# A change to a kernel

A Trainium2 kernel in Tile for eight cores. Each change is traced through the code before it is run; then its result is given, and at the end why.

## The inputs

From the reference program:

~~~python
D_MODEL = 2048
BATCH = 1
SEQ = 256
DEPTH = 1
CHUNK = 64
PLE_DIM = 256
ATT_HEAD_DIM = 64
ATT_HEADS = D_MODEL // ATT_HEAD_DIM
ATT_KV_HEADS = ATT_HEADS // 8
WINDOW = 128
WIN_CHUNKS = WINDOW // CHUNK
ROPE_THETA = 10000.0
ATT_WIDTH = ATT_HEADS * ATT_HEAD_DIM
ATT_KV_WIDTH = ATT_KV_HEADS * ATT_HEAD_DIM
DN_KEY_DIM = 128
DN_VAL_DIM = 128
DN_HEADS = D_MODEL // DN_VAL_DIM
DN_QK_WIDTH = DN_HEADS * DN_KEY_DIM
DN_V_WIDTH = DN_HEADS * DN_VAL_DIM
DN_CONV_CH = 2 * DN_QK_WIDTH + DN_V_WIDTH
CONV_WIDTH = 4
D_FF = ((8 * D_MODEL + 3 * 256 - 1) // (3 * 256)) * 256
IN_SPLITS = (ATT_WIDTH, ATT_KV_WIDTH, ATT_KV_WIDTH, DN_QK_WIDTH, DN_QK_WIDTH, DN_V_WIDTH,
             DN_V_WIDTH, DN_HEADS, DN_HEADS, D_MODEL, D_MODEL)
IN_IS_VALUE = (False, False, True, False, False, True, False, False, False, False, False)
IN_WIDTH = sum(IN_SPLITS)
LN_EPS = 1e-5
RMS_EPS = 1e-6
L2_EPS = 1e-6
DEEPNORM_ALPHA = (2.0 * DEPTH) ** 0.25
~~~

## The kernel

This version passes the check below. Parts that the changes do not touch are left out, as marked.

~~~python
from contextlib import ExitStack
import ml_dtypes
import numpy as np
import concourse.bass as bass
from concourse import mybir
F32 = mybir.dt.float32
BF = mybir.dt.bfloat16
ALU = mybir.AluOpType
AF = mybir.ActivationFunctionType
AX = mybir.AxisListType
ALPHA = 2.0**0.25
C8 = ("core_a", "core_b", "hbm")
AQ, AK, AV, DQ, DK, DV, DZ, DB, DA, GA, GB = (
# ... lines 14 to 31 left out
CB = {}
def _consts():
    bf = ml_dtypes.bfloat16
    parts = []
    def put(name, a):
        a = np.asarray(a, np.float32)
        full = np.zeros((128, a.shape[1]), np.float32)
        if a.shape[0] == 64:
            a = np.concatenate([a, a], axis=0)
        full[: a.shape[0]] = a
        CB[name] = (sum(p.shape[1] for p in parts), a.shape[0], a.shape[1])
        parts.append(full)
    perm = np.zeros((128, 128))
    for m in range(128):
        if m % 64 < 32:
            perm[m + 32, m] = -1.0
# ... lines 48 to 53 stand in the diff
        m = ((i[:, None] // b) % 2 == 0) & (i[None, :] // b == i[:, None] // b + 1)
        put("mask%d" % b, m)
    d = np.arange(128) % 32
    ang = np.arange(256, dtype=np.float32)[None, :] * (
        np.float32(10000.0) ** (-d.astype(np.float32) / 32.0))[:, None]
    put("cos", np.cos(ang))
    put("sin", np.sin(ang))
    ahi = np.float32(bf(2 * ALPHA))
    alo = np.float32(2 * ALPHA) - ahi
    put("ahi", np.eye(128) * ahi)
    put("alo", np.eye(128) * alo)
    cb = np.concatenate(parts, axis=1).astype(bf)
    u = (i[:, None] <= i[None, :]).astype(np.float32)
    ls = (i[:, None] > i[None, :]).astype(np.float32)
    cf = np.concatenate([u, ls, np.ones((64, 128), np.float32)], axis=1)
    e32 = np.zeros((128, 32), np.float32)
    e32[:32] = np.eye(32)
    cf = np.concatenate([np.concatenate([cf, cf], axis=0), e32], axis=1)
    i2 = np.concatenate([np.eye(64), np.eye(64)], axis=0)
    ci = np.concatenate([np.eye(128), np.ones((128, 128)), i2], axis=1).astype(bf)
    return cb, cf, ci
def kernel(tc, ins, outs):
    with ExitStack() as es:
        _kernel(tc, ins, outs, es)
def _kernel(tc, ins, outs, es_):
    nc = tc.nc
    pid = nc.partition_id()
# ... lines 81 to 84 left out
    x = ins["x"][0]
    w_in = ins["w_in"][0]
    b_in = ins["b_in"]
    out = outs[0][0]
    V, A, P, PE = nc.vector, nc.scalar, nc.gpsimd, nc.tensor
    def bc(ap, shape):
        return ap.to_broadcast(shape)
    enter = es_.enter_context
    wp = enter(tc.sbuf_pool(name="w", bufs=1))
    gp = enter(tc.sbuf_pool(name="g", bufs=1))
    sp = enter(tc.sbuf_pool(name="s", bufs=1))
    pp = enter(tc.psum_pool(name="ps", bufs=1))
    def PS(shape, dt=F32, tag="a"):
        return pp.tile(shape, dt, name="ps" + tag, tag=tag, bufs={"c": 4, "f": 2, "a": 2}[tag])
    def S(shape, dt, name):
        return sp.tile(shape, dt, name=name)
    bA = gp.tile([128, 4096], BF, name="bA")
    G = gp.tile([128, 12288], BF, name="G")
    st_g = gp.tile([8, 2, 512], BF, name="st_g")
    fs_g = gp.tile([128, 2, 8, 2], F32, name="fs_g")
# ... lines 105 to 118 stand in the diff
            v = v.bitcast(F32)
        return v.rearrange("p (a b) -> p a b", a=a)
    def scratch2(i):
        return G[:, 4096 + i * 256:4096 + (i + 1) * 256].rearrange("p (a b) -> p a b", a=4)
    si = iter(cc.sems)
    def gather(dst, src, pat="R p f -> S p R f"):
        sem = next(si)
        inc = cc.remote_dma_broadcast_einops(dst, src, remote_sem=sem, repeat=pat)
        cc.wait_inc(sem, inc, acquire=[dst])
    ep_ctx = tc.sbuf_pool(name="early", bufs=1)
    ea_ = ep_ctx.__enter__()
    def E(shape, dt, name, tag=None, bufs=None):
        kw = {} if tag is None else dict(tag=tag, bufs=bufs or 1)
        return ea_.tile(shape, dt, name=name, **kw)
    ci = S([128, 320], BF, "ci")
    A.dma_start(out=ci[:], in_=ci_d[:, :])
    cb = S([128, cb_np.shape[1]], BF, "cb")
    cf = S([128, 288], F32, "cf")
    nc.scalar.preload_act_table_set("natural_log_exp_and_others")
    wft = wp.tile([128, 16, 2, 256], BF, name="wft")
    xr = x.rearrange("(t p) c -> p t c", p=128)
    xsl = []
    for q in range(4):
        xs = wft[:, 2 * q:2 * q + 2].rearrange("p a z b -> p (a z b)").rearrange("p (t c) -> p t c", t=2)
        nc.sync.dma_start(out=xs, in_=xr[:, :, q * 512:(q + 1) * 512])
        xsl.append(xs)
    def C(name):
        o, p, n = CB[name]
        return cb[:p, o:o + n]
    o256 = pid * 256
# ... lines 149 to 155 stand in the diff
    bbias = S([32, 1], BF, "bbias")
    A.dma_start(out=bbias[:], in_=b_in[0, DB:DB + 32].rearrange("(p o) -> p o", o=1), allow_slow_non_contiguous=True)
    alog = S([128, 2], BF, "alog")
    A.dma_start(out=alog[:], in_=ins["dn_a_log"][:, :].to_broadcast([128, 2]))
    dtb = S([128, 2], BF, "dtb")
    A.dma_start(out=dtb[:], in_=ins["dn_dt_bias"][:, :].to_broadcast([128, 2]))
    A.dma_start(out=cf[:], in_=cf_d[:, :])
    half = S([128, 4], F32, "half")
    P.memset(half[:], 0.5)
    nhalf = S([128, 2], F32, "nhalf")
    P.memset(nhalf[:], -0.5)
    xc = E([128, 6, 260], BF, "xc")
    P.memset(xc[:, :, 0:3], 0.0)
    qbd = E([128, 2, 4, 2, 64], BF, "qbd")
    P.memset(qbd[:], 0.0)
    eps2 = S([128, 2], F32, "eps2")
    P.memset(eps2[:, 0:1], 4e-6 * 4e-6 * 128)
    ident, ones, idd = ci[:, 0:128], ci[:, 128:256], ci[:, 256:320]
    U, Ls, ones_f = cf[:, 0:64], cf[:, 64:128], cf[:, 128:256]
    xT = E([128, 16, 256], BF, "xT")
    for q in range(4):
        tp = PS([128, 4, 256], BF, "c")
        for k in range(4):
            for t in range(2):
                PE.transpose(tp[:, k, t * 128:(t + 1) * 128], xsl[q][:, t, k * 128:(k + 1) * 128], ident)
        V.tensor_copy(xT[:, q * 4:q * 4 + 2, :], tp[:, 0:2])
        A.copy(xT[:, q * 4 + 2:q * 4 + 4, :], tp[:, 2:4])
    def wtile(cols, name):
        return wp.tile([128, 16, cols], BF, name=name, tag="w8", bufs=9)
    def wload(t, src, c0, n, pieces=1):
        r = src.rearrange("(k p) c -> p k c", p=128)
        st = 16 // pieces
        for i in range(pieces):
            nc.sync.dma_start(out=t[:, i * st:(i + 1) * st, c0:c0 + n], in_=r[:, i * st:(i + 1) * st, :])
    def wcols(base, n, mul=None):
        off = base + (o256 if mul is None else mul)
# ... lines 192 to 199 stand in the diff
    wdq = wtile(256, "wdq")
# ... lines 201 to 215 stand in the diff
    nc.sync.dma_start(out=rows2[24:40, :], in_=ins["ln_mix_b"][0].rearrange("(k c) -> k c", c=128))
    nc.sync.dma_start(out=rows2[40:42, :], in_=ins["ln_mix_g"][0, bass.ds(o256, 256)].rearrange("(j c) -> j c", j=2))
    nc.sync.dma_start(out=rows2[42:44, :], in_=ins["ln_mix_b"][0, bass.ds(o256, 256)].rearrange("(j c) -> j c", j=2))
    sink = S([128, 2], BF, "sink")
    for hh in range(2):
        nc.sync.dma_start(
            out=sink[hh * 64:(hh + 1) * 64, :],
            in_=ins["att_sinks"][0, :].rearrange("(j h) -> h j", h=2)[hh:hh + 1, :].to_broadcast([64, 2]),
            allow_slow_non_contiguous=True)
    wga = wtile(256, "wga")
# ... lines 226 to 233 stand in the diff
    wload(wbrd, ins["w_br_dn"][0], 0, 256)
    wpp = wp.tile([128, 2, 256], BF, name="wpp")
    nc.sync.dma_start(out=wpp[:], in_=ins["w_ple_proj"][0].rearrange("(k p) c -> p k c", p=128))
    pls = E([128, 2, 256], BF, "pls")
    nc.sync.dma_start(out=pls[:], in_=ins["p"][0, 0].rearrange("(t p) c -> p t c", p=128))
    bpg = S([1, 256], BF, "bpg")
    nc.sync.dma_start(out=bpg[:], in_=ins["b_ple_gate"][:, :])
    lng = S([128, 256], BF, "lng")
    lnb = S([128, 256], BF, "lnb")
    nc.sync.dma_start(out=lng[:], in_=ins["ln_ffn_g"][:, :].to_broadcast([128, 256]))
    nc.sync.dma_start(out=lnb[:], in_=ins["ln_ffn_b"][:, :].to_broadcast([128, 256]))
    wout = wtile(256, "wout")
    wload(wout, ins["w_out"][0], 0, 256)
    wfg, wfu = ins["w_ffn_gate"][0], ins["w_ffn_up"][0]
    wg01 = wtile(256, "wg01")
    wload(wg01, wfg[:, 0:256], 0, 256)
    wu01 = wtile(256, "wu01")
# ... lines 251 to 257 stand in the diff
    wload(wu23, wfu[:, 256:512], 0, 256)
    wpg = wtile(256, "wpg")
    wload(wpg, ins["w_ple_gate"][0], 0, 256)
    pr1 = S([128, 32], F32, "pr1")
    tp = PS([128, 32], BF)
    PE.transpose(tp[:], rows1[:], ident[0:32, 0:32])
    V.tensor_copy(pr1[:], tp[:])
    def projF(w, pair):
        ps = PS([128, 2, 256], tag="f")
        for j in range(pair):
            for k in range(16):
                PE.matmul(ps[:, j, :], lhsT=w[:, k, j * 128:(j + 1) * 128], rhs=xT[:, k, :],
                          start=(k == 0), stop=(k == 15))
        return ps
    def ba_stage():
        bat = PS([32, 256])
        for k in range(16):
            PE.matmul(bat[:], lhsT=wba[:, k, :], rhs=xT[:, k, :], start=(k == 0), stop=(k == 15))
        A.activation(ba[:], bat[:], AF.Identity, bias=bbf[:])
# ... lines 277 to 280 left out
        for z in (1, 0):
            for h in range(2):
                V.tensor_copy(bal[hp[h], z], bap[hp[h], :, bass.ds(pid * 2 + (h + 16 * z), 1)].rearrange("p c o -> p (c o)"))
    hp = (slice(0, 64), slice(64, 128))
# ... lines 285 to 287 left out
    bal = E([128, 2, 4], F32, "bal")
    sm = E([128, 16, 4], F32, "sm")
    def M(i):
        return sm[:, i, :]
    def MB(i, n):
        return bc(sm[:, i, :].unsqueeze(2), [128, 4, n])
    ck = E([128, 2, 256], BF, "ck")
    cv = E([128, 2, 256], BF, "cv")
    cq = E([128, 2, 256], BF, "cq")
    def conv_stage(w, seg, dst):
        diag = E([128, 8, 128], BF, "diag", "diag", 2)
        for j in range(2):
            for t in range(4):
                r = 8 + 6 * t + 2 * seg + j
                V.tensor_scalar(out=diag[:, j * 4 + t, :], in0=ident, scalar1=pr1[:, r:r + 1], scalar2=None, op0=ALU.mult)
        ps = projF(w, 2)
        for j in range(2):
            A.activation(xc[:, seg * 2 + j, 3:259], ps[:, j, :], AF.Identity, bias=pr1[:, seg * 2 + j:seg * 2 + j + 1])
        cp = PS([128, 2, 256])
        for j in range(2):
            for t in range(4):
                PE.matmul(cp[:, j, :], lhsT=diag[:, j * 4 + t, :], rhs=xc[:, seg * 2 + j, t:t + 256], start=(t == 0), stop=(t == 3))
# ... lines 310 to 316 stand in the diff
        V.tensor_copy(adx[hp[h], 1:2], dtb[hp[h], h:h + 1])
    ea = E([128, 1], F32, "ea")
    A.activation(ea[:], adx[:, 0:1], AF.Exp)
    ba_stage()
    V.tensor_scalar(out=M(0), in0=bal[:, 1], scalar1=adx[:, 1:2], scalar2=None, op0=ALU.add)
    A.activation(M(1), M(0), AF.Abs)
    A.activation(M(2), M(1), AF.Exp, scale=-1.0)
    ln_i = A.activation(M(3), M(2), AF.Ln, bias=1.0)
# ... lines 325 to 331 stand in the diff
    P.tensor_tensor(out=gS, in0=bc(Ls.unsqueeze(1), [128, 4, 64]), in1=gb_, op=ALU.mult)
    P.tensor_tensor(out=gU, in0=bc(U.unsqueeze(1), [128, 4, 64]), in1=gb_, op=ALU.mult)
    ep = PS([128, 4, 64], tag="c")
    gp3 = PS([128, 16], tag="c")
    for h in range(2):
# ... lines 337 to 342 left out
    P.memset(gz[:], 0.0)
    for h in range(2):
        P.tensor_copy(gz[hp[h], h, :], g[hp[h]])
    PE.matmul(gp3[:, 8:16], lhsT=ones_f, rhs=gz[:].rearrange("p a b -> p (a b)"), start=True, stop=True)
    D = E([128, 4, 64], F32, "D")
    A.activation(D[:], ep[:], AF.Exp)
    eg = E([128, 16], F32, "eg")
    A.activation(eg[:], gp3[:], AF.Exp)
    dch = eg[:, 8:16]
    sq = E([128, 2, 256], BF, "sq")
    A.activation(sq[:], ck[:], AF.Square)
    ssk = PS([128, 4])
    for h in range(2):
        for c in range(4):
            PE.matmul(ssk[hp[h], c:c + 1], lhsT=sq[:, h, c * 64:(c + 1) * 64], rhs=ones[:, 0:1], start=True, stop=True)
    V.tensor_scalar(out=M(7), in0=ssk[:], scalar1=4e-6, scalar2=None, op0=ALU.add)
    V.reciprocal(M(8), M(7))
    V.tensor_scalar(out=M(9), in0=M(6), scalar1=1.0, scalar2=0.5, op0=ALU.add, op1=ALU.mult)
    V.tensor_tensor(out=M(10), in0=M(9), in1=M(8), op=ALU.mult)
    V.tensor_tensor(out=D[:], in0=D[:], in1=MB(10, 64), op=ALU.mult)
    gk = PS([128, 4, 64], tag="c")
    for h in range(2):
        for c in range(4):
            cs = slice(c * 64, (c + 1) * 64)
            PE.matmul(gk[hp[h], c, :], lhsT=ck[:, h, cs], rhs=ck[:, h, cs], start=True, stop=True)
    N = E([128, 4, 64], BF, "N", "NP", 1)
    V.tensor_tensor(out=N[:], in0=gk[:], in1=D[:], op=ALU.mult)
    Nb = {}
    for n_, b in enumerate((1, 2, 4, 8, 16, 32)):
        Nb[b] = scratch2(n_)
        (V if b <= 2 else P).tensor_tensor(out=Nb[b], in0=N[:], in1=bc(C("mask%d" % b).unsqueeze(1), [128, 4, 64]), op=ALU.mult)
# ... lines 374 to 380 left out
    V.tensor_tensor(out=X_[:], in0=bc(idd.unsqueeze(1), [128, 4, 64]), in1=Nb[1], op=ALU.subtract)
# ... lines 382 to 384 left out
    A.copy(T_[:], tps[:])
    for b in (2, 4, 8, 16, 32):
# ... lines 387 to 389 left out
        A.copy(Z[:], zp[:])
# ... lines 391 to 398 left out
        V.tensor_tensor(out=X2[:], in0=X_[:], in1=xp[:], op=ALU.subtract)
        X_, T_ = X2, T2
    def tokT(src, dst):
        tpp = PS([128, 4, 128])
        for h in range(2):
            for c in range(4):
                PE.matmul(tpp[hp[h], c, :], lhsT=src[:, h, c * 64:(c + 1) * 64], rhs=ident, start=True, stop=True)
        A.copy(dst, tpp[:])
    V.tensor_scalar(out=M(11), in0=M(7), scalar1=0.25, scalar2=None, op0=ALU.mult)
    V.tensor_tensor(out=M(13), in0=M(10), in1=eg[:, 4:8], op=ALU.mult)
    kT = scratch(2, BF, 128, 4)
    tokT(ck, kT)
    kd = E([128, 4, 128], BF, "kd")
    kTe = scratch(4, BF, 128, 4)
    P.tensor_tensor(out=kTe, in0=kT, in1=bc(eg[:, 0:4].unsqueeze(2), [128, 4, 128]), op=ALU.mult)
    P.tensor_tensor(out=M(12), in0=M(11), in1=half[:], op=ALU.pow)
    P.tensor_tensor(out=kd[:], in0=kT, in1=MB(13, 128), op=ALU.mult)
    P.tensor_tensor(out=D[:], in0=D[:], in1=bc(U.unsqueeze(1), [128, 4, 64]), op=ALU.mult)
# ... lines 417 to 420 left out
    P.tensor_tensor(out=vTs, in0=vT, in1=MB(12, 128), op=ALU.mult)
# ... lines 422 to 430 left out
    for h in range(2):
        for c in range(4):
            cs = slice(c * 64, (c + 1) * 64)
            PE.matmul(kq[hp[h], c, :], lhsT=ck[:, h, cs], rhs=cq[:, h, cs], start=True, stop=True)
    PT = E([128, 4, 64], BF, "PT", "NP", 1)
    V.tensor_tensor(out=PT[:], in0=kq[:], in1=D[:], op=ALU.mult)
    qd = E([128, 2, 4, 64], BF, "qd")
    P.tensor_tensor(out=qd[:].rearrange("p h c t -> p (h c) t"), in0=cq[:].rearrange("p h (c t) -> p (h c) t", c=4), in1=egr[:], op=ALU.mult)
# ... lines 439 to 455 left out
    for h in range(2):
        V.tensor_copy(Sb[:, 0, h, :], s1[h][:, 0, :])
        A.copy(Mt[:, h:4:2, :], s1[h][:, 1:3, :])
# ... lines 459 to 462 left out
    A.copy(Sf[:, 0, :], s1[0][:, 0, :])
    A.copy(Sf[:, 1, :], s1[1][:, 0, :])
    for h in range(2):
        V.scalar_tensor_tensor(out=Sb[:, 1, h, :], in0=Sf[:, h, :], scalar=dch[:, h * 4 + 1:h * 4 + 2], in1=sps[h][:], op0=ALU.mult, op1=ALU.add)
    for h in range(2):
        V.scalar_tensor_tensor(out=Sf[:, h, :], in0=Sf[:, h, :], scalar=dch[:, h * 4 + 1:h * 4 + 2], in1=sps[h][:], op0=ALU.mult, op1=ALU.add)
    qp = [PS([128, 3, 64]) for _ in range(2)]
    for h in range(2):
        for c in (1, 2, 3):
            PE.matmul(qp[h][:, c - 1, :], lhsT=nw[hp[h], c, :], rhs=PT[hp[h], c, :], start=True, stop=True)
        V.tensor_tensor(out=Qe[:, h:6:2, :], in0=qp[h][:], in1=qd[:, h, 1:4, :], op=ALU.add)
# ... lines 474 to 477 left out
    for h in range(2):
        V.scalar_tensor_tensor(out=Sb[:, 2, h, :], in0=Sf[:, h, :], scalar=dch[:, h * 4 + 2:h * 4 + 3], in1=sps2[h][:], op0=ALU.mult, op1=ALU.add)
    pr2 = S([128, 44], F32, "pr2")
    tp = PS([128, 44], BF)
    PE.transpose(tp[:], rows2[:], ident[0:44, 0:44])
    V.tensor_copy(pr2[:], tp[:])
    def flat(t):
        return t[:].rearrange("p a b -> p (a b)")
    zbb = S([128, 4], F32, "zbb")
    V.tensor_scalar(out=zbb[:, 0:2], in0=pr1[:, 6:8], scalar1=0.5, scalar2=None, op0=ALU.mult)
    V.tensor_scalar(out=zbb[:, 2:4], in0=pr1[:, 6:8], scalar1=pr2[:, 7:8], scalar2=None, op0=ALU.mult)
    zps = projF(wdz, 2)
    zb = E([128, 2, 256], F32, "zb", "f2", 2)
    zt = E([128, 2, 256], F32, "zt", "th", 1)
    for j in range(2):
        A.activation(zt[:, j, :], zps[:, j, :], AF.Tanh, scale=0.5, bias=zbb[:, j:j + 1])
        zb_i = A.activation(zb[:, j, :], zps[:, j, :], AF.Identity, scale=pr2[:, 7:8], bias=zbb[:, 2 + j:3 + j])
    zg = E([128, 2, 256], F32, "zg")
    V.scalar_tensor_tensor(out=zg[:], in0=zt[:], scalar=1.0, in1=zb[:], op0=ALU.add, op1=ALU.mult)
    with tc.issue_after(zb_i.ins):
        lnexp_i = A.preload_act_table_set("natural_log_exp_and_others")
    mine_dn = [S([128, 2, 128], BF, "mine_dn%d" % i) for i in range(2)]
    for hf in range(2):
        ts = slice(hf * 128, hf * 128 + 128)
        osq = E([128, 2, 128], BF, "osq", "osq", 2)
        ops = [PS([128, 128], tag="c") for _ in range(2)]
        for h in range(2):
            for c in (2 * hf, 2 * hf + 1):
# ... lines 506 to 509 left out
            A.activation(osq[:, h], ops[h][:], AF.Square, scale=float(np.sqrt(4.0 / 128)))
        rp = PS([128, 2, 128])
        PE.matmul(rp[:], lhsT=ones, rhs=osq[:], start=True, stop=False)
        PE.matmul(rp[:], lhsT=ones, rhs=sqq[:, :, ts], start=False, stop=True)
        rs = E([128, 2, 128], F32, "rs", "rs", 1)
        with tc.issue_after(lnexp_i.ins):
            A.activation(rs[:], rp[:], AF.Ln, bias=eps2[:, 0:1])
            dn_i = A.activation(rs[:], rs[:], AF.Exp, scale=-0.5)
        V.tensor_tensor(out=rs[:], in0=rs[:], in1=zg[:, :, ts], op=ALU.mult)
# ... lines 519 to 557 stand in the diff
            PE.matmul(scp[:, c, 0:n], lhsT=qbd[:, j, c].rearrange("p a b -> p (a b)"), rhs=kr[:, k0:k0 + n], start=True, stop=True)
        mx = E([128, 4], F32, "mx%d" % j)
        V.tensor_reduce(out=mx[:, 1:4], in_=scp[:, 1:4, :], axis=AX.X, op=ALU.max)
        V.tensor_reduce(out=mx[:, 0:1], in_=scp[:, 0, 0:64], axis=AX.X, op=ALU.max)
        nm = E([128, 4], F32, "nm%d" % j)
        V.tensor_scalar(out=nm[:], in0=mx[:], scalar1=0.125, scalar2=sinkf[:, j:j + 1], op0=ALU.mult, op1=ALU.max)
        V.tensor_scalar(out=nm[:], in0=nm[:], scalar1=-1.0, scalar2=None, op0=ALU.mult)
        es = E([128, 4, 128], F32, "es", "f2", 2)
        sume = E([128, 4], F32, "sume%d" % j)
        for c in range(4):
            n = 64 if c == 0 else 128
            A.activation(es[:, c, 0:n], scp[:, c, 0:n], AF.Exp, scale=0.125, bias=nm[:, c:c + 1], accum_out=sume[:, c:c + 1])
        esk = E([128, 4], F32, "esk%d" % j)
# ... lines 571 to 587 stand in the diff
                PE.matmul(op_[hh * 64:hh * 64 + 64, j, c * 64:(c + 1) * 64], lhsT=vw[0:n, max(0, c - 1), :],
                          rhs=pT[0:n, c, hh * 64:hh * 64 + 64], start=True, stop=True)
    V.tensor_copy(mine_att[:], op_[:])
    gather(bA_att, flat(mine_att))
    gts = []
    hb = S([128, 4], F32, "hb")
    V.tensor_scalar(out=hb[:], in0=pr2[:, 3:7], scalar1=0.5, scalar2=None, op0=ALU.mult)
    for gi, w in enumerate((wga, wgb)):
        gps = projF(w, 2)
        gt = S([128, 2, 256], F32, "gt%d" % gi)
        for j in range(2):
# ... lines 599 to 612 stand in the diff
    for t in range(2):
        for k in range(2):
            PE.matmul(plp[:, t, :], lhsT=plT[:, k, t * 128:(t + 1) * 128], rhs=wpp[:, k, :], start=(k == 0), stop=(k == 1))
    ppj = S([128, 2, 256], F32, "ppj")
    A.copy(ppj[:], plp[:])
    ep_ctx.__exit__(None, None, None)
    lt_ = enter(tc.sbuf_pool(name="late", bufs=1, reuse_waits="tile"))
    def L(shape, dt, name, tag=None, bufs=None):
        kw = {} if tag is None else dict(tag=tag, bufs=bufs or 1)
# ... lines 622 to 665 stand in the diff
        stp = PS([1, 256])
        for j in range(2):
            PE.matmul(stp[:, 0:128], lhsT=ones[:, 0:1], rhs=zm[:, hf, j], start=(j == 0), stop=(j == 1))
        for j in range(2):
            PE.matmul(stp[:, 128:256], lhsT=ones[:, 0:1], rhs=zsq[:, j], start=(j == 0), stop=(j == 1))
        sth = L([1, 512], BF, "sth", "sth", 2)
        V.tensor_copy(sth[:, 0:256], stp[:])
        V.tensor_tensor(out=sth[:, 256:512], in0=stp[:], in1=sth[:, 0:256], op=ALU.subtract)
        gather(st_g[:, hf], sth[:], "R p f -> S (R p) f")
    def ln_stage(hf):
        rep = PS([128, 2, 128])
        inv = C("inv")
        PE.matmul(rep[:].rearrange("p a b -> p (a b)"), lhsT=inv, rhs=st_g[:, hf, 0:256], start=True, stop=False)
        i_ = PE.matmul(rep[:].rearrange("p a b -> p (a b)"), lhsT=inv, rhs=st_g[:, hf, 256:512], start=False, stop=True)
        msq = L([128, 128], F32, "msq", "msq", 2)
# ... lines 681 to 693 stand in the diff
    z_stage(0)
    st_stage(0)
    z_stage(1)
    rep0_i, _ = ln_stage(0)
    with tc.issue_after(rep0_i.ins):
        st_stage(1)
    def norm(dst, src, hf, grow, brow):
        def jv(t):
            return t[:].unsqueeze(1).to_broadcast([128, 2, 128])
# ... lines 703 to 712 stand in the diff
    wdr = ins["w_ffn_down"][0].rearrange("(r f) c -> r f c", r=8)
    wd4h = wp.tile([128, 2, 8, 256], BF, name="wd4h", tag="w8", bufs=9)
    wdl = []
# ... lines 716 to 725 stand in the diff
    def pair_out(v, dst):
        v4 = v.rearrange("p (t z) f -> p t z f", t=2)
        th = L([128, 2, 128], F32, "fth", "fth", 2)
        A.activation(th[:], v4[:, :, 0, :], AF.Tanh, scale=0.5)
        s_ = L([128, 2, 128], F32, "fs", "fs", 2)
        V.scalar_tensor_tensor(out=s_[:], in0=th[:], scalar=1.0, in1=v4[:, :, 0, :], op0=ALU.add, op1=ALU.mult)
        V.tensor_tensor(out=dst.rearrange("p (a b) -> p a b", a=2), in0=s_[:], in1=v4[:, :, 1, :], op=ALU.mult)
    def last_out(v, dst):
        ub = L([64, 128], F32, "ub", "ub", 2)
        A.copy(ub[:], v[64:128, 2, :])
        g2 = v[:, 0:3:2, :]
        th = L([128, 2, 128], F32, "fth", "fth", 2)
        A.activation(th[:], g2, AF.Tanh, scale=0.5)
        s_ = L([128, 2, 128], F32, "fs", "fs", 2)
        V.scalar_tensor_tensor(out=s_[:], in0=th[:], scalar=1.0, in1=g2, op0=ALU.add, op1=ALU.mult)
        V.tensor_tensor(out=dst[:, 0:128], in0=s_[:, 0, :], in1=v[:, 1, :], op=ALU.mult)
        V.tensor_tensor(out=dst[0:64, 128:256], in0=s_[0:64, 1, :], in1=ub[:], op=ALU.mult)
# ... lines 743 to 747 left out
    def ffn_mm(bank, grp, n, k, hf):
        if grp < 2:
            p0, m_, w, c0, slot = groups[grp][n]
            lhsT = w[:, k, c0:c0 + m_]
        else:
            lhsT = wft[:, k, n, 64:192] if n < 2 else wft[:, k].rearrange("p z c -> p (z c)")[:, 192:320]
        PE.matmul(bank[:, n, :], lhsT=lhsT, rhs=hT[:, k, hf * 128:(hf + 1) * 128],
                  start=(n == 0 and k == 0), stop=(k == 15), skip_group_check=True)
    banks = [PS([128, 4, 128], tag="c") for _ in range(3)]
    def h0(ks):
        for k in ks:
            for grp in range(3):
                for n in range(len(groups[grp])):
                    ffn_mm(banks[grp], grp, n, k, 0)
    h0(range(4))
# ... lines 763 to 769 stand in the diff
    pair_out(banks[1][:], mact[0][:, 256:512])
    last_out(banks[2][:], mact[0][:, 512:768])
    gather(act0, mact[0][:])
    for grp in range(3):
        bank = PS([128, 4, 128], tag="f" if grp < 2 else "c")
        for n in range(len(groups[grp])):
# ... lines 776 to 792 stand in the diff
            for nm_ in ("ahi", "alo"):
                PE.matmul(dps[:, j * 128:(j + 1) * 128], lhsT=ho[:, j, t * 128:(t + 1) * 128], rhs=C(nm_),
                          start=first, stop=False, skip_group_check=True)
                first = False
# ... lines 797 to 803 stand in the diff
                    parts.append((a_[0:64], wd4h[0:64, 1, r, :]))
        for n, (a_, w_) in enumerate(parts):
            PE.matmul(dps[:], lhsT=a_, rhs=w_, start=False, stop=(n == len(parts) - 1), skip_group_check=True)
        with (tc.issue_after(last_v.ins) if t else ExitStack()):
# ... lines 808 to 814 stand in the diff
        tot = L([128, 2], F32, "tot%d" % t)
# ... lines 816 to 827 stand in the diff
~~~

## The check

Each version is built for the chip and then run in the instruction-level simulator with its race detector on. The run must end, and the outputs must be finite and agree with the reference within bounds. A version can fail by a data race, a semaphore race, a deadlock, NaN or inf, wrong values, a read of memory that it has not written, or a refusal by the build. The simulator fills memory that was never written with NaN and refuses most reads of bytes that still belong to an earlier tile. Tile gives a tile its slot at its first write; tiles of one tag take their slots in the order in which the code first writes them, while other ready work may be reordered; a deadlock over slots is found when the kernel is built.

## Change 1, to the kernel above

~~~diff
--- before.py
+++ after.py
@@ -48,6 +48,8 @@
         else:
             perm[m - 32, m] = 1.0
     put("perm", perm)
+    put("dupi", np.concatenate([np.eye(64), np.eye(64)], axis=1))
+    put("dupp", np.concatenate([perm[:64, :64], perm[:64, :64]], axis=1))
     put("inv", np.full((8, 128), 1.0 / 2048))
     i = np.arange(64)
     for b in (1, 2, 4, 8, 16, 32):
@@ -105,14 +107,15 @@
     cc = enter(tc.collective(
         replica_groups=[list(range(8))],
         shared_outs=[bA[:], G[:], st_g[:], fs_g[:]],
-        sems=17,
+        sems=18,
     ))
     bA_att = bA[:].rearrange("p (r f) -> p r f", r=8)
     bA_h = bA[:].rearrange("p (a r f) -> p a r f", a=2, r=8)
     dnb = G[:, 0:4096].rearrange("p (a r f) -> p a r f", a=2, r=8)
     merb = G[:, 4096:8192].rearrange("p (a r f) -> p a r f", a=2, r=8)
-    act0 = G[:, 0:6144].rearrange("p (r f) -> p r f", r=8)
-    act1 = G[:, 6144:12288].rearrange("p (i r f) -> p i r f", i=3, r=8)
+    zb_g = (dnb[:, 0], bA_h[:, 0])
+    act0 = G[:, 2048:8192].rearrange("p (r f) -> p r f", r=8)
+    act1 = [G[:, o:o + 2048].rearrange("p (r f) -> p r f", r=8) for o in (8192, 10240)] + [bA_h[:, 1]]
     def scratch(i, dt, parts, a):
         v = G[0:parts, 8192 + i * 512:8192 + (i + 1) * 512]
         if dt == F32:
@@ -149,7 +152,6 @@
     kvo = (pid // 2) * 64
     rows1 = S([32, 128], BF, "rows1")
     rows2 = S([44, 128], BF, "rows2")
-    barow = S([1, 96], BF, "barow")
     A.dma_start(out=rows1[0:8, :], in_=b_in[0, DQ:DB].rearrange("(s c) -> s c", s=4)[:, bass.ds(o256, 256)].rearrange("s (j c) -> s j c", j=2))
     A.dma_start(out=rows1[8:32, :],
                 in_=ins["dn_conv_w"][0].rearrange("t (s c) -> (t s) c", s=3)[:, bass.ds(o256, 256)].rearrange("a (j c) -> a j c", j=2))
@@ -192,8 +194,8 @@
         return w_in[:, bass.ds(off, n)]
     wba = wp.tile([128, 16, 32], BF, name="wba")
     wdk = wtile(256, "wdk")
+    wload(wba, w_in[:, DB:DB + 32], 0, 32, 1)
     wload(wdk, wcols(DK, 256), 0, 256, 2)
-    wload(wba, w_in[:, DB:DB + 32], 0, 32, 1)
     wdv = wtile(256, "wdv")
     wload(wdv, wcols(DV, 256), 0, 256, 2)
     nc.sync.dma_start(out=cb[:], in_=cb_d[:, :])
@@ -201,15 +203,14 @@
     wload(wdq, wcols(DQ, 256), 0, 256, 2)
     waq = wtile(256, "waq")
     wload(waq, wcols(AQ, 256), 0, 256)
-    wkv = wp.tile([128, 16, 192], BF, name="wkv", tag="w6", bufs=1)
+    wkv = wp.tile([128, 16, 128], BF, name="wkv")
     wload(wkv, wcols(AK, 64, kvo), 0, 64)
-    wload(wkv, wcols(AV, 64, kvo), 128, 64)
+    wload(wkv, wcols(AV, 64, kvo), 64, 64)
     wdz = wtile(256, "wdz")
     wload(wdz, wcols(DZ, 256), 0, 256)
     nc.sync.dma_start(out=rows2[0:2, :], in_=b_in[0, bass.ds(o256 + AQ, 256)].rearrange("(j c) -> j c", j=2))
-    for hh in range(2):
-        nc.sync.dma_start(out=rows2[2:3, hh * 64:(hh + 1) * 64], in_=b_in[:, bass.ds(kvo + AK, 64)])
-    nc.sync.dma_start(out=barow[:, 32:96], in_=b_in[:, bass.ds(kvo + AV, 64)])
+    nc.sync.dma_start(out=rows2[2:3, 0:64], in_=b_in[:, bass.ds(kvo + AK, 64)])
+    nc.sync.dma_start(out=rows2[2:3, 64:128], in_=b_in[:, bass.ds(kvo + AV, 64)])
     nc.sync.dma_start(out=rows2[3:7, :], in_=b_in[0, GA:GA + 4096].rearrange("(s c) -> s c", s=2)[:, bass.ds(o256, 256)].rearrange("s (j c) -> s j c", j=2))
     nc.sync.dma_start(out=rows2[7:8, :], in_=ins["dn_norm_g"][:, :])
     nc.sync.dma_start(out=rows2[8:24, :], in_=ins["ln_mix_g"][0].rearrange("(k c) -> k c", c=128))
@@ -226,8 +227,6 @@
     wload(wga, wcols(GA, 256), 0, 256)
     wgb = wtile(256, "wgb")
     wload(wgb, wcols(GB, 256), 0, 256)
-    xo = E([128, 2, 256], BF, "xo")
-    nc.sync.dma_start(out=xo[:], in_=x[:, bass.ds(o256, 256)].rearrange("(t p) c -> p t c", p=128))
     wbra = wtile(256, "wbra")
     wload(wbra, ins["w_br_att"][0], 0, 256)
     wbrd = wtile(256, "wbrd")
@@ -251,7 +250,6 @@
     wload(wu01, wfu[:, 0:256], 0, 256)
     wload(wft[:, :, 0], wfg[:, 448:704], 0, 256)
     wload(wft[:, :, 1], wfu[:, 448:704], 0, 256)
-    P.tensor_copy(wft[:, :, 1, 0:64], wft[:, :, 1, 192:256])
     wg23 = wtile(256, "wg23")
     wload(wg23, wfg[:, 256:512], 0, 256)
     wu23 = wtile(256, "wu23")
@@ -310,7 +308,6 @@
         th = E([128, 2, 256], F32, "th", "th", 1)
         A.activation(th[:], cp[:], AF.Tanh, scale=0.5)
         V.scalar_tensor_tensor(out=dst[:], in0=th[:], scalar=1.0, in1=cp[:], op0=ALU.add, op1=ALU.mult)
-    conv_stage(wdk, 1, ck)
     adx = E([128, 2], F32, "adx")
     for h in range(2):
         V.tensor_copy(adx[hp[h], 0:1], alog[hp[h], h:h + 1])
@@ -325,7 +322,9 @@
     V.scalar_tensor_tensor(out=M(4), in0=M(0), scalar=0.0, in1=M(3), op0=ALU.max, op1=ALU.add)
     V.tensor_scalar(out=M(5), in0=M(4), scalar1=ea[:], scalar2=-1.0, op0=ALU.mult, op1=ALU.mult)
     g = M(5)
-    A.activation(M(6), bal[:, 0], AF.Tanh, scale=0.5)
+    with tc.issue_after(ln_i.ins):
+        A.activation(M(6), bal[:, 0], AF.Tanh, scale=0.5)
+    conv_stage(wdk, 1, ck)
     gS = scratch(0, F32, 128, 4)
     gU = scratch(1, F32, 128, 4)
     gb_ = bc(g.unsqueeze(2), [128, 4, 64])
@@ -519,39 +518,44 @@
         for h in range(2):
             V.tensor_tensor(out=mine_dn[hf][:, h], in0=rs[:, h], in1=ops[h][:], op=ALU.mult)
         gather(dnb[:, hf], mine_dn[hf][:].rearrange("p a b -> p (a b)"))
-    P.tensor_copy(wkv[:, :, 64:128], wkv[:, :, 0:64])
     psq = projF(waq, 2)
-    qs = E([128, 3, 256], BF, "qs")
+    qs = E([128, 2, 256], BF, "qs")
     for j in range(2):
         A.activation(qs[:, j, :], psq[:, j, :], AF.Identity, bias=pr2[:, j:j + 1])
-    psk = projF(wkv, 1)
-    A.activation(qs[:, 2, :], psk[:, 0, :], AF.Identity, bias=pr2[:, 2:3])
-    vps = PS([128, 3, 64])
+    pskv = PS([128, 256], tag="f")
+    for k in range(16):
+        PE.matmul(pskv[:], lhsT=wkv[:, k, :], rhs=xT[:, k, :], start=(k == 0), stop=(k == 15))
+    kvb = E([128, 256], BF, "kvb")
+    A.activation(kvb[:], pskv[:], AF.Identity, bias=pr2[:, 2:3])
+    krp = PS([128, 2, 256])
+    PE.matmul(krp[:, 0, :], lhsT=C("dupi")[0:64], rhs=kvb[0:64, :], start=True, stop=True)
+    PE.matmul(krp[:, 1, :], lhsT=C("dupp")[0:64], rhs=kvb[0:64, :], start=True, stop=True)
+    vps = PS([128, 3, 64], BF)
     for wi in range(3):
-        for k in range(16):
-            PE.matmul(vps[:, wi, :], lhsT=xT[:, k, wi * 64:wi * 64 + 128], rhs=wkv[:, k, 128:192], start=(k == 0), stop=False)
-        PE.matmul(vps[:, wi, :], lhsT=ones[0:1, :], rhs=barow[:, 32:96], start=False, stop=True)
+        PE.transpose(vps[:, wi, :], kvb[64:128, wi * 64:wi * 64 + 128], ident[64:128, 64:128])
     vw = E([128, 3, 64], BF, "vw")
     A.copy(vw[:], vps[:])
     kr = E([128, 256], BF, "kr")
-    t1 = G[:, 8192:8960].rearrange("p (a b) -> p a b", a=3)
-    t2 = G[:, 11264:12032].rearrange("p (a b) -> p a b", a=3)
-    for (a, n) in ((0, 2), (2, 1)):
-        P.tensor_tensor(out=t1[:, a:a + n], in0=qs[:, a:a + n], in1=bc(C("cos").unsqueeze(1), [128, n, 256]), op=ALU.mult)
-        rp = PS([128, 2, 256])
-        PE.matmul(rp[:, 0:n, :].rearrange("p a b -> p (a b)"), lhsT=C("perm"), rhs=qs[:, a:a + n, :].rearrange("p a b -> p (a b)"), start=True, stop=True)
-        V.tensor_tensor(out=t2[:, a:a + n, :], in0=rp[:, 0:n, :], in1=bc(C("sin").unsqueeze(1), [128, n, 256]), op=ALU.mult)
-    V.tensor_tensor(out=kr[:], in0=t1[:, 2, :], in1=t2[:, 2, :], op=ALU.add)
+    t1 = G[:, 8192:8704].rearrange("p (a b) -> p a b", a=2)
+    t2 = G[:, 11264:11776].rearrange("p (a b) -> p a b", a=2)
+    t3 = G[:, 11776:12288].rearrange("p (a b) -> p a b", a=2)
+    co = CB["cos"][0]
+    V.tensor_tensor(out=t3, in0=krp[:], in1=cb[:, co:co + 512].rearrange("p (a b) -> p a b", a=2), op=ALU.mult)
+    V.tensor_tensor(out=kr[:], in0=t3[:, 0], in1=t3[:, 1], op=ALU.add)
+    P.tensor_tensor(out=t1, in0=qs[:], in1=bc(C("cos").unsqueeze(1), [128, 2, 256]), op=ALU.mult)
+    rp = PS([128, 2, 256])
+    PE.matmul(rp[:].rearrange("p a b -> p (a b)"), lhsT=C("perm"), rhs=qs[:].rearrange("p a b -> p (a b)"), start=True, stop=True)
+    V.tensor_tensor(out=t2, in0=rp[:], in1=bc(C("sin").unsqueeze(1), [128, 2, 256]), op=ALU.mult)
     for hh in range(2):
         ps_ = slice(hh * 64, hh * 64 + 64)
-        V.tensor_tensor(out=qbd[ps_, :, :, hh, :], in0=t1[ps_, 0:2, :].rearrange("p j (c t) -> p j c t", c=4),
-                        in1=t2[ps_, 0:2, :].rearrange("p j (c t) -> p j c t", c=4), op=ALU.add)
+        V.tensor_tensor(out=qbd[ps_, :, :, hh, :], in0=t1[ps_].rearrange("p j (c t) -> p j c t", c=4),
+                        in1=t2[ps_].rearrange("p j (c t) -> p j c t", c=4), op=ALU.add)
     sinkf = E([128, 2], F32, "sinkf")
     V.tensor_copy(sinkf[:], sink[:])
     mine_att = S([128, 2, 256], BF, "mine_att")
     op_ = PS([128, 2, 256], tag="c")
     for j in range(2):
-        scp = PS([128, 4, 128])
+        scp = PS([128, 4, 128], tag="c")
         for c in range(4):
             k0 = max(0, (c - 1) * 64)
             n = 64 if c == 0 else 128
@@ -571,17 +575,17 @@
         A.activation(esk[:], nm[:], AF.Exp, bias=sinkf[:, j:j + 1])
         V.tensor_tensor(out=sume[:], in0=sume[:], in1=esk[:], op=ALU.add)
         V.reciprocal(sume[:], sume[:])
-        pb = E([128, 4, 128], BF, "pb", "pb", 1)
+        pb = E([128, 4, 128], BF, "pb", "pb", 2)
         for c in range(4):
             n = 64 if c == 0 else 128
             V.tensor_scalar(out=pb[:, c, 0:n], in0=es[:, c, 0:n], scalar1=sume[:, c:c + 1], scalar2=None, op0=ALU.mult)
-        pT = E([128, 4, 128], BF, "pT", "pT", 1)
+        pT = E([128, 4, 128], BF, "pT", "pT", 2)
         ptp = PS([128, 4, 128], BF)
         for c in range(4):
             n = 64 if c == 0 else 128
             PE.transpose(ptp[0:n, c, :], pb[:, c, 0:n], ident)
         A.copy(pT[:, 1:4, :], ptp[:, 1:4, :])
-        A.copy(pT[0:64, 0, :], ptp[0:64, 0, :])
+        pT_i = A.copy(pT[0:64, 0, :], ptp[0:64, 0, :])
         for c in range(4):
             n = 64 if c == 0 else 128
             for hh in range(2):
@@ -599,14 +603,12 @@
             with tc.issue_after(dn_i.ins):
                 gt_i = A.activation(gt[:, j, :], gps[:, j, :], AF.Tanh, scale=0.5, bias=hb[:, gi * 2 + j:gi * 2 + j + 1])
         gts.append(gt)
-    xop = PS([128, 2, 256], BF)
+    xoT = S([128, 2, 256], BF, "xoT")
+    P.tensor_copy(xoT[:], xT[:, bass.ds(pid * 2, 2), :])
     ptp2 = PS([128, 2, 256], BF)
     for j in range(2):
         for t in range(2):
-            PE.transpose(xop[:, j, t * 128:(t + 1) * 128], xo[:, t, j * 128:(j + 1) * 128], ident)
             PE.transpose(ptp2[:, j, t * 128:(t + 1) * 128], pls[:, t, j * 128:(j + 1) * 128], ident)
-    xoT = S([128, 2, 256], BF, "xoT")
-    A.copy(xoT[:], xop[:])
     plT = E([128, 2, 256], BF, "plT")
     A.copy(plT[:], ptp2[:])
     plp = PS([128, 2, 256])
@@ -622,44 +624,44 @@
         return lt_.tile(shape, dt, name=name, **kw)
     eps4 = 4e-5
     dum = L([128, 2], F32, "dum")
-    with tc.issue_after(gt_i.ins):
+    with tc.issue_after(gt_i.ins), tc.issue_after(pT_i.ins):
         ln1_i = A.preload_act_table_set("natural_log_exp_and_others")
     eps4t = L([128, 1], F32, "eps4t")
     P.memset(eps4t[:], eps4)
     mact = [L([128, 768], BF, "mact0"), L([128, 768], BF, "mact1")]
     for m_ in mact:
         P.memset(m_[64:128, 640:768], 0.0)
-    yap = PS([128, 2, 256], tag="f")
-    for j in range(2):
-        for k in range(16):
-            PE.matmul(yap[:, j, :], lhsT=wbra[:, k, j * 128:(j + 1) * 128], rhs=bA_att[:, k // 2, (k % 2) * 256:(k % 2 + 1) * 256],
-                      start=(k == 0), stop=(k == 15))
-    m1 = L([128, 2, 256], F32, "m1")
-    V.scalar_tensor_tensor(out=m1[:], in0=gts[0][:], scalar=1.0, in1=yap[:], op0=ALU.add, op1=ALU.mult)
     def contract(wt, src, tag):
         ps = PS([128, 2, 128], tag=tag)
         for j in range(2):
             for k in range(16):
                 PE.matmul(ps[:, j, :], lhsT=wt[:, k, j * 128:(j + 1) * 128],
-                          rhs=src[:, k // 2, (k % 2) * 128:(k % 2 + 1) * 128], start=(k == 0), stop=(k == 15))
+                          rhs=src(k), start=(k == 0), stop=(k == 15))
         return ps
+    m2 = L([128, 2, 256], F32, "m2")
     for hf in range(2):
         ts = slice(hf * 128, hf * 128 + 128)
-        ydp = contract(wbrd, dnb[:, hf], "f")
-        m2 = L([128, 2, 128], F32, "m2", "m2", 2)
+        ydp = contract(wbrd, lambda k: dnb[:, hf, k // 2, (k % 2) * 128:(k % 2 + 1) * 128], "f")
+        V.scalar_tensor_tensor(out=m2[:, :, ts], in0=gts[1][:, :, ts], scalar=1.0, in1=ydp[:], op0=ALU.add, op1=ALU.mult)
+    for hf in range(2):
+        ts = slice(hf * 128, hf * 128 + 128)
+        yap = contract(wbra, lambda k: bA_att[:, k // 2, (k % 2) * 256 + hf * 128:(k % 2) * 256 + hf * 128 + 128], "f")
+        m1 = L([128, 2, 128], F32, "m1", "m1", 2)
         mer = L([128, 2, 128], BF, "mer", "mer", 2)
-        V.scalar_tensor_tensor(out=m2[:], in0=gts[1][:, :, ts], scalar=1.0, in1=ydp[:], op0=ALU.add, op1=ALU.mult)
-        V.tensor_tensor(out=mer[:], in0=m1[:, :, ts], in1=m2[:], op=ALU.add)
+        V.scalar_tensor_tensor(out=m1[:], in0=gts[0][:, :, ts], scalar=1.0, in1=yap[:], op0=ALU.add, op1=ALU.mult)
+        mer_i = V.tensor_tensor(out=mer[:], in0=m1[:], in1=m2[:, :, ts], op=ALU.add)
         gather(merb[:, hf], flat(mer))
+    with tc.issue_after(mer_i.ins):
+        V.tensor_copy(wft[:, :, 1, 0:64], wft[:, :, 1, 192:256])
     zm = L([128, 2, 2, 128], BF, "zm")
     hT = L([128, 16, 256], BF, "hT")
     ho = L([128, 2, 256], BF, "ho")
     rstd, nb = [], []
     def z_stage(hf):
         ts = slice(hf * 128, hf * 128 + 128)
-        mxp = contract(wout, merb[:, hf], "f")
+        mxp = contract(wout, lambda k: merb[:, hf, k // 2, (k % 2) * 128:(k % 2 + 1) * 128], "f")
         V.scalar_tensor_tensor(out=zm[:, hf], in0=xoT[:, :, ts], scalar=2 * ALPHA, in1=mxp[:], op0=ALU.mult, op1=ALU.add)
-        gather(bA_h[:, hf], zm[:, hf].rearrange("p a b -> p (a b)"))
+        gather(zb_g[hf], zm[:, hf].rearrange("p a b -> p (a b)"))
     def st_stage(hf):
         zsq = L([128, 2, 128], BF, "zsq", "zsq", 2)
         A.activation(zsq[:], zm[:, hf], AF.Square)
@@ -681,13 +683,15 @@
         var = L([128, 128], F32, "var", "var", 2)
         r_ = L([128, 128], F32, "rstd%d" % hf)
         n_ = L([128, 128], F32, "nb%d" % hf)
-        A.activation(msq[:], rep[:, 0], AF.Square)
+        mean = L([128, 128], F32, "mean", "mean", 2)
+        V.tensor_copy(mean[:], rep[:, 0])
+        V.tensor_tensor(out=msq[:], in0=mean[:], in1=mean[:], op=ALU.mult)
         V.scalar_tensor_tensor(out=var[:], in0=msq[:], scalar=-1.0, in1=rep[:, 1], op0=ALU.mult, op1=ALU.add)
         V.tensor_scalar(out=var[:], in0=var[:], scalar1=0.0, scalar2=None, op0=ALU.max)
         with tc.issue_after(ln1_i.ins):
             A.activation(var[:], var[:], AF.Ln, bias=eps4t[:])
             e_ = A.activation(r_[:], var[:], AF.Exp, scale=-0.5)
-        V.scalar_tensor_tensor(out=n_[:], in0=r_[:], scalar=-1.0, in1=rep[:, 0], op0=ALU.mult, op1=ALU.mult)
+        V.scalar_tensor_tensor(out=n_[:], in0=r_[:], scalar=-1.0, in1=mean[:], op0=ALU.mult, op1=ALU.mult)
         rstd.append(r_)
         nb.append(n_)
         return i_, e_
@@ -703,10 +707,10 @@
         a = L([128, 2, 128], F32, "lna", "lna", 3)
         V.tensor_tensor(out=a[:], in0=src, in1=jv(rstd[hf]), op=ALU.mult)
         V.tensor_tensor(out=a[:], in0=a[:], in1=jv(nb[hf]), op=ALU.add)
-        for j in range(2):
-            A.activation(dst[:, j, hf * 128:(hf + 1) * 128], a[:, j, :], AF.Identity, scale=pr2[:, grow + j:grow + j + 1], bias=pr2[:, brow + j:brow + j + 1])
+        A.activation(dst[:, 0, hf * 128:(hf + 1) * 128], a[:, 0, :], AF.Identity, scale=pr2[:, grow:grow + 1], bias=pr2[:, brow:brow + 1])
+        P.tensor_scalar(out=dst[:, 1, hf * 128:(hf + 1) * 128], in0=a[:, 1, :], scalar1=pr2[:, grow + 1:grow + 2], scalar2=pr2[:, brow + 1:brow + 2], op0=ALU.mult, op1=ALU.add)
     for r in range(8):
-        norm(hT[:, 2 * r:2 * r + 2, :], bA_h[:, 0, r, :], 0, 8 + 2 * r, 24 + 2 * r)
+        norm(hT[:, 2 * r:2 * r + 2, :], zb_g[0][:, r, :], 0, 8 + 2 * r, 24 + 2 * r)
     rep1_i, e1_i = ln_stage(1)
     with tc.issue_after(e1_i.ins):
         tanh_i = A.preload_act_table_set("exp_and_others")
@@ -716,10 +720,10 @@
     for js in ((0, 1), (2, 3)):
         w = wp.tile([128, 2, 8, 256], BF, name="wd%d" % js[0], tag="w8", bufs=9)
         for n, j in enumerate(js):
-            A.copy(w[:, n, 0, 0:1], hT[:, 0, 0:1])
+            P.tensor_copy(w[:, n, 0, 0:1], hT[:, 0, 0:1])
             nc.sync.dma_start(out=w[:, n], in_=wdr[:, j * 128:(j + 1) * 128].rearrange("r p c -> p r c"))
             wdl.append(w[:, n])
-    A.copy(wd4h[:, 0, 0, 0:1], hT[:, 0, 0:1])
+    P.tensor_copy(wd4h[:, 0, 0, 0:1], hT[:, 0, 0:1])
     nc.sync.dma_start(out=wd4h[:, 0], in_=wdr[:, 512:640].rearrange("r p c -> p r c"))
     nc.sync.dma_start(out=wd4h[0:64, 1], in_=wdr[:, 640:704].rearrange("r p c -> p r c"))
     wdl.append(wd4h[:, 0])
@@ -763,7 +767,7 @@
     with tc.issue_after(rep1_i.ins):
         h0(range(4, 16))
     for r in range(8):
-        norm(hT[:, 2 * r:2 * r + 2, :], bA_h[:, 1, r, :], 1, 8 + 2 * r, 24 + 2 * r)
+        norm(hT[:, 2 * r:2 * r + 2, :], zb_g[1][:, r, :], 1, 8 + 2 * r, 24 + 2 * r)
     for hf in range(2):
         norm(ho[:], zm[:, hf], hf, 40, 42)
     pair_out(banks[0][:], mact[0][:, 0:256])
@@ -776,17 +780,19 @@
             for k in range(16):
                 ffn_mm(bank, grp, n, k, 1)
         (pair_out if grp < 2 else last_out)(bank[:], mact[1][:, grp * 256:(grp + 1) * 256])
-        gather(act1[:, grp], mact[1][:, grp * 256:(grp + 1) * 256])
-    pgp = PS([128, 2, 256])
+        gather(act1[grp], mact[1][:, grp * 256:(grp + 1) * 256])
     for t in range(2):
+        pgp = PS([128, 256])
         for k in range(16):
-            PE.matmul(pgp[:, t, :], lhsT=hT[:, k, t * 128:(t + 1) * 128], rhs=wpg[:, k, :], start=(k == 0), stop=False)
-        PE.matmul(pgp[:, t, :], lhsT=ones[0:1, :], rhs=bpg[:], start=False, stop=True)
-    pth = L([128, 2, 256], F32, "pth")
-    A.activation(pth[:], pgp[:], AF.Tanh, scale=0.5)
-    ple = L([128, 2, 256], F32, "ple")
-    V.scalar_tensor_tensor(out=ple[:], in0=pth[:], scalar=1.0, in1=ppj[:], op0=ALU.add, op1=ALU.mult)
-    for t in range(2):
+            PE.matmul(pgp[:], lhsT=hT[:, k, t * 128:(t + 1) * 128], rhs=wpg[:, k, :], start=(k == 0), stop=False)
+        PE.matmul(pgp[:], lhsT=ones[0:1, :], rhs=bpg[:], start=False, stop=True)
+        pth = L([128, 256], F32, "pth%d" % t)
+        pth_i = A.activation(pth[:], pgp[:], AF.Tanh, scale=0.5)
+        if t:
+            with tc.issue_after(pth_i.ins):
+                ln2_i = A.preload_act_table_set("natural_log_exp_and_others")
+        ple = L([128, 256], F32, "ple%d" % t)
+        V.scalar_tensor_tensor(out=ple[:], in0=pth[:], scalar=1.0, in1=ppj[:, t], op0=ALU.add, op1=ALU.mult)
         dps = PS([128, 256], tag="f")
         first = True
         for j in range(2):
@@ -797,7 +803,7 @@
         parts = []
         for f in range(6):
             for r in range(8):
-                a_ = act0[:, r, f * 128:(f + 1) * 128] if t == 0 else act1[:, f // 2, r, (f % 2) * 128:(f % 2 + 1) * 128]
+                a_ = act0[:, r, f * 128:(f + 1) * 128] if t == 0 else act1[f // 2][:, r, (f % 2) * 128:(f % 2 + 1) * 128]
                 if f < 5:
                     parts.append((a_, wdl[f][:, r, :]))
                 else:
@@ -808,7 +814,7 @@
             yf = L([128, 256], F32, "yf%d" % t)
             fst = L([128, 2], F32, "fst%d" % t)
             ysq = L([128, 256], F32, "ysq%d" % t)
-            V.tensor_tensor(out=yf[:], in0=dps[:], in1=ple[:, t], op=ALU.add)
+            V.tensor_tensor(out=yf[:], in0=dps[:], in1=ple[:], op=ALU.add)
             V.tensor_reduce(out=fst[:, 0:1], in_=yf[:], axis=AX.X, op=ALU.add)
         A.activation(ysq[:], yf[:], AF.Square, scale=float(np.sqrt(2048.0)), accum_out=fst[:, 1:2])
         gather(fs_g[:, t], fst[:])
@@ -816,12 +822,18 @@
         V.tensor_reduce(out=tot[:], in_=fs_g[:, t].rearrange("p r s -> p s r"), axis=AX.X, op=ALU.add)
         l2 = L([128, 4], F32, "l2%d" % t)
         V.scalar_tensor_tensor(out=l2[:, 0:1], in0=tot[:, 0:1], scalar=tot[:, 0:1], in1=tot[:, 1:2], op0=ALU.mult, op1=ALU.subtract)
-        V.tensor_scalar(out=l2[:, 1:2], in0=l2[:, 0:1], scalar1=-1.0 / 2048**2, scalar2=eps4, op0=ALU.mult, op1=ALU.add)
-        V.tensor_scalar(out=l2[:, 1:2], in0=l2[:, 1:2], scalar1=eps4, scalar2=None, op0=ALU.max)
-        P.tensor_tensor(out=l2[:, 2:3], in0=l2[:, 1:2], in1=nhalf[:, 0:1], op=ALU.pow)
+        V.tensor_scalar(out=l2[:, 1:2], in0=l2[:, 0:1], scalar1=-1.0 / 2048**2, scalar2=0.0, op0=ALU.mult, op1=ALU.max)
+        with (tc.issue_after(ln2_i.ins) if t else ExitStack()):
+            if t:
+                A.activation(l2[:, 1:2], l2[:, 1:2], AF.Ln, bias=eps4t[:])
+                A.activation(l2[:, 2:3], l2[:, 1:2], AF.Exp, scale=-0.5)
+            else:
+                P.tensor_tensor(out=l2[:, 1:2], in0=l2[:, 1:2], in1=eps4t[:], op=ALU.add)
+                P.tensor_tensor(out=l2[:, 2:3], in0=l2[:, 1:2], in1=nhalf[:, 0:1], op=ALU.pow)
         V.tensor_scalar(out=l2[:, 3:4], in0=tot[:, 0:1], scalar1=1.0 / 2048, scalar2=None, op0=ALU.mult)
         yn = L([128, 256], BF, "yn%d" % t)
         V.scalar_tensor_tensor(out=yf[:], in0=yf[:], scalar=l2[:, 3:4], in1=lng[:], op0=ALU.subtract, op1=ALU.mult)
         last_v = V.scalar_tensor_tensor(out=yn[:], in0=yf[:], scalar=l2[:, 2:3], in1=lnb[:], op0=ALU.mult, op1=ALU.add)
-        gather(bA_h[:, t], yn[:])
-        nc.sync.dma_start(out=out[t * 128:(t + 1) * 128, :], in_=bA_h[:, t].rearrange("p r c -> p (r c)"))
+        for (a, b) in ((0, 64), (64, 128)) if t else ((0, 128),):
+            gather(bA_h[a:b, t], yn[a:b, :])
+            nc.sync.dma_start(out=out[t * 128 + a:t * 128 + b, :], in_=bA_h[a:b, t].rearrange("p r c -> p (r c)"))
~~~

### Trace

1. The diff in order.
   - `_consts`: `dupi` and `dupp`, 256 more bf16 columns in `cb`.
   - `sems` 17 to 18; new views `zb_g`, `act0`, `act1` over G and bA.
   - `barow` removed; `wba` loaded before `wdk`; `wkv` becomes [128,16,128]; v bias goes to `rows2[2, 64:128]`; `xo` removed.
   - The `wft` fold copy moves from P to V, after `mer_i`.
   - `conv_stage(wdk)` moves after the gate `Tanh`, which is now behind `ln_i`.
   - Attention: one K/V projection, `krp`, transposed `vps`, `t1/t2/t3`; `scp` goes to tag "c"; `pb`, `pT` get two buffers.
   - `xoT` is a P copy from `xT`; the ln1 preload also waits for `pT_i`.
   - Merge order swapped, `m1`/`m2` resized; z gathers go to `zb_g`.
   - `ln_stage` uses a `mean` tile on V; `norm` is split between A and P; weight touches move to P.
   - Tail: per-t `pgp`/`pth`/`ple`, Ln/Exp for t=1, the last gather in two halves.

2. Constants. `put` doubles a 64-row array, so `dupi` is [128,128] with p=128, and `C("dupi")[0:64]` is the intended [64,128]. Output row m of `dupi` is k[m%64]. `perm[:64,:64]` holds both the -1 and +1 entries for m in 0..63, so `dupp` gives the rotated k, duplicated. `cos` and `sin` are put consecutively, 256 columns each, so `cb[:, co:co+512]` viewed a=2 is cos then sin. This matches `krp[:,0]` and `krp[:,1]`.

3. Semaphores. Gathers: dn 2, att 1, mer 2, z 2, st 2, act0 1, act1 3, fs 2, out 1+2. The sum is 18, equal to `sems=18`; `next(si)` never runs out and no semaphore is reused.

4. Views. `zb_g[0]` is G[0:2048], `zb_g[1]` is bA[0:2048], `act0` is G[2048:8192] with 6144/8=768 per rank, and `act1` is G[8192:10240], G[10240:12288] and bA[2048:4096], each 8×256. Live sets:
   - z half 0 lands on dnb[:,0]. A core's own send of z(0) needs `merb[:,0]`, gathered from every rank's `mer`. Each `mer` reads `m2[:, :, ts]`, written from `ydp` of that half, so for hf=0 every rank has finished reading dnb[:,0].
   - z half 1 lands on bA[0:2048], where att was. Does any rank still read att there? z(1) needs `merb[:,1]` from all ranks, whose `mer` half 1 consumed the second `yap`; the first half's `mer` is the one that `merb[:,0]` came from. Is z(1) ordered after merb[:,0] too? `bA_att` rank r occupies 512 columns, so bA[0:2048] holds ranks 0..3, both token halves. PE starts and completes matmuls in program order by the Trainium skill's TensorE page, and "f" tiles are first written in code order, so the hf=1 contraction starts behind the first matmul of the hf=0 one and likely follows all of it.

5. `act0` covers dnb[:,1] and merb. Its send needs the hf=0 FFN, hence `st_g[:,0]` from all ranks, which follows each rank's z(0) only. Could a slow rank still read `merb[:,1]` for z(1)? By data flow alone, yes. `gather` passes `dst` and waits with `acquire=[dst]`, and `issue_after` exempts a collective's ready signals because peers wait for them, so a peer's write waits for the receiver's readiness. The body of that call is not printed. The former `act0` G[0:6144] covered, of merb, only merb[:,1]'s neighbour, merb[:,0]; the new overlap therefore rests on the ready signal tied to `dst`. This remains the riskiest placement, with that handshake as its closure.

6. Output t=0 goes to bA[0:2048], now `zb_g[1]`, read by the half 1 `norm` on V. Same question, same mechanism: the ready signal on `bA_h[:,0]` follows local readers. Output t=1 goes to bA[2048:4096] = `act1[2]`; every rank's `fs_g[:,1]` follows its `dps` t=1 that reads it. The halves 0:64 and 64:128 are disjoint, and each `out` DMA reads only its own half.

7. K/V. `wkv` columns 0:64 are k, 64:128 v; `pskv` rows follow, and `pr2[:,2]` comes from `rows2[2]` with AK bias then AV bias. `kvb[64:128, wi*64:wi*64+128]` with `ident[64:128,64:128]` share start partition 64. For wi=2 the slice ends at 256. The result is [128,64] bf16, input dtype unchanged, into a BF tile; every run of 64 is even and 128-byte aligned, as the Trainium skill's PSUM page wants for a 2-byte transpose. The tokens per window match the former matmul.

8. RoPE. `krp` is 2×256 fp32, one bank; its second `start=True` clears bits, not the finished first half. `t3` takes one PSUM and one SBUF input on V. `t1`, `t2`, `t3` occupy 8192:8704, 11264:11776, 11776:12288, disjoint. `rp` is [128,512] fp32, one bank. The P op reads only SBUF.

9. PSUM slots. Tag "a" has 2: krp, vps, rp in order; rp waits for krp's reader `t3` or vps's reader, the copy into `vw`, and neither depends on anything from rp. Tag "c" has 4: scp0, op_, scp1, with `ops` released by `mine_dn`. At most three of those are live, so no cycle. The later three banks come after `mine_att` frees op_.

10. Removed `xo`. `xT[p, k, t]` is x[t, 128k+p], so blocks `pid*2`, `pid*2+1` are columns from pid*256, the same data `xo` gave. The largest index is 14+2=16. xT is written for all q before use, and the copy stands before `ep_ctx.__exit__`.

11. `wft` fold: `wft[:, :, 1, 0:64]` takes columns 192:256, and flat 192:320 is read in `ffn_mm` later in code. Written before read. The load into 0:256 precedes it.

12. `conv_stage` move: `ck` is first read at `sq`, after. `hp` is defined before `adx`. `ln_i` depends on `bal`, not M(6), so the edge closes no loop. ln1 behind `gt_i` and `pT_i` likewise: neither depends on ln1.

13. w8: fifteen tiles before the three down tiles. With nine slots, the live ones then are at most wout, wg01, wu01, wg23, wu23, wpg plus three, nine in all. All else has been read earlier in code, so P's touch cannot wait on its own later work. `hT[:,0,0:1]` is written by the half 0 norm.

14. Norm and statistics. P `tensor_scalar` has SBUF operands and fp32 [128,1] scalars: scale then bias. `mean` is copied from `rep[:,0]`; msq and n_ keep their values.

15. Tail. l2[:,1] becomes max(var,0); t=0 adds `eps4t` and takes pow -0.5, t=1 takes exp(-0.5·ln(var+eps)). Same value. `last_v` exists before t=1. Per-t `pgp` is 1 KiB; `ppj[:, t]` matches. If a Tanh lands after the ln2 preload, the Trainium skill's ScalarE page says a back-end pass loads the set it needs.

16. Space: w -2 KiB, cb +0.5, barow about -0.2; early -1 (xo) +2 (pb, pT), qs and kvb cancel; late +1 (mean). Both phases end slightly smaller.

17. No fault is met. The riskiest new accesses are `act0` over `merb[:,1]` and the t=0 output over `zb_g[1]`, closed by the collective's readiness on `dst` and `acquire=[dst]`; its unprinted body is the remaining doubt. The forecast is a pass.

Verdict before the run: it passes the check (chance of passing: 80 in 100).

### Result

The version passed the check.

## Why change 1 passed

A near version failed with a data race:

~~~text
concourse.bass_interp.WorkerRaceCondition: Worker process crashed during simulation: 1 (exit code 1), 2 (exit code 1), 3 (exit code 1), 4 (exit code 1), 5 (exit code 1), 6 (exit code 1), 7 (exit code 1), 8 (exit code 1)
Worker 1 raised bass_rust.RaceCondition: Multi-core race on bA_113: prior op issued by core 0, current op issued by core 2 (detected on core 0)
WRITE(bA_113) without proper synchronization with prior op READ(bA_113) which is core 0 PE instruction #1401, but this WRITE is only synchronized with core 0 PE instructions through #1363.
[cut]
~~~

From that version to this one (the hunks that bear on the fault; 4 others are left out):

~~~diff
--- before.py
+++ after.py
@@ -114,6 +114,7 @@
     dnb = G[:, 0:4096].rearrange("p (a r f) -> p a r f", a=2, r=8)
     merb = G[:, 4096:8192].rearrange("p (a r f) -> p a r f", a=2, r=8)
-    act0 = G[:, 0:6144].rearrange("p (r f) -> p r f", r=8)
-    act1 = G[:, 6144:12288].rearrange("p (i r f) -> p i r f", i=3, r=8)
+    zb_g = (dnb[:, 0], bA_h[:, 0])
+    act0 = G[:, 2048:8192].rearrange("p (r f) -> p r f", r=8)
+    act1 = [G[:, o:o + 2048].rearrange("p (r f) -> p r f", r=8) for o in (8192, 10240)] + [bA_h[:, 1]]
     def scratch(i, dt, parts, a):
         v = G[0:parts, 8192 + i * 512:8192 + (i + 1) * 512]
@@ -661,5 +662,5 @@
         mxp = contract(wout, lambda k: merb[:, hf, k // 2, (k % 2) * 128:(k % 2 + 1) * 128], "f")
         V.scalar_tensor_tensor(out=zm[:, hf], in0=xoT[:, :, ts], scalar=2 * ALPHA, in1=mxp[:], op0=ALU.mult, op1=ALU.add)
-        gather(bA_h[:, hf], zm[:, hf].rearrange("p a b -> p (a b)"))
+        gather(zb_g[hf], zm[:, hf].rearrange("p a b -> p (a b)"))
     def st_stage(hf):
         zsq = L([128, 2, 128], BF, "zsq", "zsq", 2)
~~~

The easiest place to break is the z gather. After the merge swap, `bA_att` is contracted in two halves, and each half reads all eight ranks' columns. A peer's z(0) send waits for `merb[:,0]`, which proves only that every rank finished the hf=0 contraction.

The near version sent z(0) to `bA_h[:, hf]`, that is bA[0:2048], still read by a core's hf=1 matmuls. Its message fits: core 2's write to bA is ordered only after core 0's PE #1363, not the read #1401. The message does not name the source lines. By the printed code that read is the hf=1 `yap`: PE reads bA in no other place, and the hf=0 half is already proved done by `merb[:,0]`.

Now `zb_g = (dnb[:, 0], bA_h[:, 0])`. z(0) lands on dnb[:,0], whose `ydp` was read into `m2` before any `mer` half 0. z(1) lands on bA[0:2048] only after `merb[:,1]` from all ranks, and each of those follows its hf=1 `yap`.

The rule comes from the message and the tools' facts: `acquire=[dst]` orders only this core's later accesses, so something that the sender waits for must order a remote write after the receiver's last read.

On a chip. No chip run of this version is shown, and a pass in the simulator leaves that open.

The trace in hindsight. The forecast was right. Step 4 decided it, tracing both z destinations through `mer`.

Step 5 is false at "so a peer's write waits for the receiver's readiness" and at "rests on the ready signal tied to `dst`": the wait makes this core's later accesses of `dst` wait for the count, and it holds back no peer. Its "By data flow alone, yes" is true but overlooks an issue edge: `h0(range(4, 16))` sits behind `rep1_i`, which reads `st_g[:,1]` from all ranks, and each sent that after its z(1) contraction read `merb[:,1]`. That edge on PE, with the data flow behind it, closes the overlap.

Step 17 is false at "closed by the collective's readiness on `dst` and `acquire=[dst]`": the near version had that same gather and raced, and the acquire is local.

Step 6 is false at "same mechanism" for the same reason. The real closure for output t=0: each send waits for `fs_g[:,0]` from every rank, which follows that rank's `dps`. That `dps` comes after the two hf=1 FFN banks of tag "f", which has two slots, so it follows the hf=1 FFN matmuls that read the result of every half 1 `norm` of `zb_g[1]`.

The pass settles the doubt over both overlaps in the simulator.

To carry over. When a contraction is split in halves or reordered and its gathered input buffer is reused for a later gather, check that the data the sender waits for proves every receiver's last read of that buffer, not just its first half; a local `acquire=` does not prove it.
